# A change to a kernel

A Trainium2 kernel in Tile. Each change is traced through the code before it is run; then its result is given, and at the end why.

## The inputs

From the reference program:

~~~python
D_MODEL = 2048
BATCH = 1
SEQ = 256
DEPTH = 1
GRID_W = 64
CTX_LEN = 256
EPS = 1e-6
N_MOD = 6
ATTN_WIDTH = D_MODEL // 2
ATTN_HEAD_DIM = 64
ATTN_VDIM = 2 * ATTN_HEAD_DIM
ATTN_HEADS = ATTN_WIDTH // ATTN_VDIM
ATTN_QK = ATTN_HEADS * 2 * ATTN_HEAD_DIM
Q_BLOCK = 128
ROPE_BASE = 10000.0
REC_WIDTH = D_MODEL // 2
REC_KDIM = 128
REC_VDIM = 128
REC_HEADS = REC_WIDTH // REC_VDIM
REC_K = REC_HEADS * REC_KDIM
REC_CHUNK = 64
FFN_DIM = 256 * ((8 * D_MODEL // 3 + 255) // 256)
CONV_W = 3
IN_SPLITS = (ATTN_QK, ATTN_WIDTH, REC_K, REC_K, REC_WIDTH,
             ATTN_QK, REC_K, REC_WIDTH, D_MODEL, D_MODEL)
CTX_KV_WIDTH = ATTN_QK + ATTN_WIDTH + 2 * REC_K + REC_WIDTH
IN_WIDTH = CTX_KV_WIDTH + ATTN_QK + REC_K + REC_WIDTH + 2 * D_MODEL
kernel_name = "hybrid_diffattn_hgrn2_convffn_dit"
_first_inputs = setup_inputs
_narrow_inputs = setup_inputs
~~~

The reference program's inputs, by name, type and shape:

~~~text
x: float32 [1, 256, 2048]
c: float32 [1, 2048]
ctx: float32 [1, 256, 2048]
c_ctx: float32 [2048]
w_mod: float32 [1, 2048, 12288]
b_mod: float32 [1, 12288]
norm1_w: float32 [1, 2048]
w_in: float32 [1, 2048, 12288]
lam_q1: float32 [1, 64]
lam_k1: float32 [1, 64]
lam_q2: float32 [1, 64]
lam_k2: float32 [1, 64]
subln_w: float32 [1, 128]
rec_lb: float32 [2, 2, 1024]
rec_gnorm_w: float32 [1, 1024]
w_branch_attn: float32 [1, 1024, 2048]
w_branch_rec: float32 [1, 1024, 2048]
w_out: float32 [1, 2048, 2048]
norm2_w: float32 [1, 2048]
w_up: float32 [1, 2048, 11264]
conv_w: float32 [1, 3, 11264]
conv_b: float32 [1, 11264]
w_down: float32 [1, 5632, 2048]
final_norm_w: float32 [2048]
~~~

## The kernel

This version passes the check below. Parts that the changes do not touch are left out, as marked.

~~~python
from contextlib import ExitStack
import concourse.bass as bass
import concourse.tile as tile
from concourse import mybir
from concourse.masks import make_identity
from concourse._compat import with_exitstack
F32 = mybir.dt.float32
F32R = mybir.dt.float32r
U32 = mybir.dt.uint32
AF = mybir.ActivationFunctionType
ALU = mybir.AluOpType
AX = mybir.AxisListType
PSUM = bass.MemoryType.PSUM
P = 128
D = 2048
T = 256
KT = D // P
EPS = 1e-6
FT = 44
LAM_INIT = 0.8 - 0.6 * 1.0
AK, AV, RFF, RFB, RI, AQ, RQ, RG, GA, GR = 0, 8, 16, 24, 32, 40, 48, 56, 64, 80
GROUP0 = [AK, AV, AK + 1, AV + 1, RFF, RFB, RI]
NB = 10
C1 = 3
BG_ATT0 = 0.5
BG_ATT, BG_REC, BG_MRG = 0.7, 0.1, 0.6
LEVELS = [1, 2, 4, 8, 16, 32, 64, 128]
_COLS = {}
_n = 0
for _name, _w in (("bmod", 96), ("n1w", 16), ("n2w", 16), ("fnw", 16), ("cw", 264), ("cb", 88), ("subw", 1),
                  ("gw", 8), ("lb", 32)):
    _COLS[_name] = (_n, _w)
    _n += _w
NCST = _n
@with_exitstack
def body(ctx, tc, cst_d, sel_d, cb_d, ccol_d, wn_d, xT_d, xc_d, lam_d, rope_d, mask_d, wm_d, wg0_d, win_d, wba_d,
         wbr_d, wout_d, wu0_d, wup_d, wdn_d, out_d):
    nc = tc.nc
    act, dve, pool, pe, dma = nc.scalar, nc.vector, nc.gpsimd, nc.tensor, nc.sync
    cpool = ctx.enter_context(tc.tile_pool(name="cpool", bufs=1))
    stg = ctx.enter_context(tc.tile_pool(name="stg", bufs=1))
    big = ctx.enter_context(tc.tile_pool(name="big", bufs=1))
    acc = ctx.enter_context(tc.tile_pool(name="acc", bufs=3, space=PSUM))
    cst = cpool.tile([P, NCST], F32, name="cst")
    def col(name, i=0, n=1):
        o, w = _COLS[name]
        return cst[:, o + i:o + i + n]
    ident = cpool.tile([P, P], F32, name="ident")
    make_identity(nc, ident)
    ones = cpool.tile([P, P], F32, name="ones")
    pool.memset(ones, 1.0)
    epst = cpool.tile([P, 1], F32, name="epst")
    pool.memset(epst, EPS)
    def stage(src, n):
        raw = stg.tile([P, 1024], F32, tag="raw", name="raw", bufs=4)
        dma.dma_start(raw[:, :n], src)
        hi = stg.tile([P, 1024], F32R, tag="whi", name="whi", bufs=3)
        lo = stg.tile([P, 1024], F32R, tag="wlo", name="wlo", bufs=3)
        with tc.high_priority(offset=400):
            act.copy(hi[:, :n], raw[:, :n])
            dve.tensor_sub(lo[:, :n], raw[:, :n], hi[:, :n].bitcast(F32))
        return hi, lo
    def mm3(ps, wh, wl, xh, xl, first, last):
        pe.matmul(ps, wh, xh, start=first, stop=False)
        pe.matmul(ps, wh, xl, start=False, stop=False)
        pe.matmul(ps, wl, xh, start=False, stop=last)
    flows = []
    bg_rate = [0.0, 0.0]
    depth = [2]
    bgf = [None]
    held, age = [], [2]
    def background_end(least=0):
        while held and held[0][0] >= least:
            _, raw, c_, dst = held.pop(0)
            dve.scalar_tensor_tensor(raw, raw, 1.0, c_, op0=ALU.mult, op1=ALU.mult, accum_out=dst)
    def tick(n):
        for item in held:
# ... lines 78 to 91 left out
    def start(gen):
        flows.append([gen, 0])
        tick(0)
    def drain():
        while flows:
            tick(1)
    def gemm(ps, units, xs):
        k = 0
        for src, n in units:
            hi, lo = stage(src, n)
            for i in range(n // P):
                mm3(ps, hi[:, i * P:(i + 1) * P], lo[:, i * P:(i + 1) * P], xs[k][:, 0], xs[k][:, 1], k == 0,
                    k == len(xs) - 1)
                k += 1
            tick(2)
        assert k == len(xs)
    def gemm2_unit(ps, src, n, xs, k):
        hi, lo = stage(src, n)
        for i in range(n // P):
            c_ = slice(i * P, (i + 1) * P)
            pe.matmul(ps, hi[:, c_], xs[k][:, :, :T], start=k == 0, stop=False)
            pe.matmul(ps[:, :T], lo[:, c_], xs[k][:, 0, :T], start=False, stop=k == len(xs) - 1)
            k += 1
        tick(1)
        return k
    def gemm2(tiles_, xs):
        ks = [0] * len(tiles_)
        for u in range(len(tiles_[0][1])):
            for i, (ps, units) in enumerate(tiles_):
                ks[i] = gemm2_unit(ps, *units[u], xs, ks[i])
        assert all(k == len(xs) for k in ks)
    def fold(dst, ps):
        act.copy(dst, ps[:, :T])
        dve.tensor_add(dst, dst, ps[:, T:])
    modv = cpool.tile([P, 96], F32, name="modv")
    modp = cpool.tile([P, 64, 2], F32, name="modp")
    sel = cpool.tile([P, 2], F32, name="sel")
    hx = [None] * KT
    xpair = [big.tile([P, 2, 512], F32, tag="x1", name=f"xp{i}", bufs=4) for i in range(4)]
    xraw = [xpair[k // 2][:, k % 2] for k in range(8)]
    xraw += [big.tile([P, 512], F32, tag="ar", name=f"xraw{k}", bufs=16) for k in range(8, KT)]
    g0raw = {}
    with ExitStack() as es:
        st = es.enter_context(tc.tile_pool(name="st", bufs=1))
        sps = es.enter_context(tc.tile_pool(name="sps", bufs=1, space=PSUM))
        def bank(name):
            return sps.tile([P, 512], F32, tag="b", name=name, bufs=5)
        ccol = st.tile([P, 2, KT], F32, name="ccol")
        dma.dma_start(ccol, ccol_d)
        csg = st.tile([P, 2, KT], F32, name="csg")
        act.activation(csg, ccol, AF.Sigmoid)
        cz = st.tile([P, KT, 32], F32, name="cz")
        pool.memset(cz, 0.0)
        for v in range(2):
            dve.tensor_mul(cz[:, :, v], ccol[:, v], csg[:, v])
        nraw = {}
        def mm(*args, **kw):
            tc.keep_in_program_order(pe.matmul(*args, **kw))
        def nat_load(q):
            for i in range(4):
                r = st.tile([P, 4, 256], F32, tag="nraw", name="nraw", bufs=NB)
                dma.dma_start(r, wn_d[q, i])
                nraw[q, i] = r
        def nat(q):
            nb = bank("nat")
            for k in range(KT):
                g = k % 4
                mm(nb[32 * g:32 * g + 32, :256], cz[:, k], nraw[q, k // 4][:, k % 4], start=k < 4, stop=k >= KT - 4)
            ns = st.tile([P, 256], F32, tag="ns", name="ns", bufs=2)
            act.copy(ns, nb[:, :256])
            return nb, ns
        def nat_sum(nb, ns):
            for i in range(2):
                mm(nb[:, 256 + 2 * i:258 + 2 * i], ns[:, i * P:(i + 1) * P], sel, start=True, stop=True)
        w1 = st.tile([P, KT, 2], F32, name="w1")
        sh = st.tile([P, KT, 2], F32, name="sh")
        b1 = st.tile([P, KT], F32, name="b1")
        def make_h(k, nb, pin=lambda ins: ins):
            pin(dve.tensor_scalar(w1[:, k], nb[:, 256:258], b1[:, k:k + 1], col("n1w", k), op0=ALU.add,
                                  op1=ALU.mult))
            dve.tensor_scalar(sh[:, k], nb[:, 258:260], col("bmod", k), None, op0=ALU.add)
            hx[k] = big.tile([P, 2, 512], F32R, tag="h", name=f"h{k}", bufs=16)
            hf = st.tile([P, 512], F32, tag="hf", name="hf", bufs=2)
            for v in range(2):
                c_ = slice(v * 256, (v + 1) * 256)
                act.activation(hx[k][:, 0, c_], xraw[k][:, c_], AF.Identity, scale=w1[:, k, v:v + 1],
                               bias=sh[:, k, v:v + 1])
                dve.tensor_scalar(hf[:, c_], xraw[k][:, c_], w1[:, k, v:v + 1], sh[:, k, v:v + 1], op0=ALU.mult,
                                  op1=ALU.add)
            dve.tensor_sub(hx[k][:, 1], hf, hx[k][:, 0].bitcast(F32))
        def k_step(k, tiles_):
            hi, lo = staged[k]
            for i in tiles_:
                c_ = slice(i * P, (i + 1) * P)
                mm(g0[i], hi[:, c_], hx[k][:, 0], start=k == 0, stop=False)
                mm(g0[i], lo[:, c_], hx[k][:, 0], start=False, stop=False)
                mm(g0[i], hi[:, c_], hx[k][:, 1], start=False, stop=k == KT - 1)
        wraw, staged = {}, {}
        def w_load(k):
            wraw[k] = stg.tile([P, 1024], F32, tag="raw", name="raw", bufs=4)
            dma.dma_start(wraw[k][:, :896], wg0_d[k])
        def w_split(k, pin=lambda ins: ins):
            hi = stg.tile([P, 1024], F32R, tag="whi", name="whi", bufs=3)
            lo = stg.tile([P, 1024], F32R, tag="wlo", name="wlo", bufs=3)
            act.copy(hi[:, :896], wraw[k][:, :896])
            pin(dve.tensor_sub(lo[:, :896], wraw[k][:, :896], hi[:, :896].bitcast(F32)))
            staged[k] = hi, lo
        warm0 = st.tile([P, 1], F32, name="warm0")
        act.activation(warm0, epst, AF.Sqrt)
        ssq = bank("ssq")
        for k in range(0, KT, 2):
            sq = big.tile([P, 2, 512], F32, tag="h", name="sq", bufs=16)
            last = k == KT - 2
            if k < 8:
                dma.dma_start(xpair[k // 2], xc_d[:, k:k + 2])
                act.activation(sq, xpair[k // 2], AF.Square)
            else:
                if k == 8:
                    dma.dma_start(sel, sel_d)
                for i in range(2):
                    dma.dma_start(xraw[k + i], xc_d[:, k + i])
                act.activation(sq[:, 0], xraw[k], AF.Square)
                dve.tensor_mul(sq[:, 1], xraw[k + 1], xraw[k + 1])
            if not last:
                dve.tensor_add(sq[:, 0], sq[:, 0], sq[:, 1])
            for i in range(1 + last):
                pe.matmul(ssq, ones, sq[:, i], start=k == 0, stop=last and i == 1)
        nat_load(0)
        w_load(0)
        dma.dma_start(cst, cst_d)
        rstd = st.tile([P, 512], F32, name="rstd")
        act.activation(rstd, ssq, AF.Sqrt, bias=epst, scale=1.0 / D)
        tc.keep_in_program_order(dve.reciprocal(rstd, rstd))
        def scale_x(k):
            if k < KT:
                tc.keep_in_program_order(dve.tensor_mul(xraw[k], xraw[k], rstd))
        scale_x(0)
        g0 = [acc.tile([P, 512], F32, tag="acc", name="acc") for _ in range(3)]
        g0 += [bank("g0") for _ in range(4)]
        for q in range(KT + 1):
            if q + 1 < KT:
                nat_load(q + 1)
                w_load(q + 1)
            if q > 1:
                w_split(q - 1)
            if q == 0:
                tc.keep_in_program_order(dve.tensor_scalar_add(b1, col("bmod", 16, KT), 1.0))
                w_split(0, tc.keep_in_program_order)
            n0, n1 = {1: (3, 4), 2: (2, 4)}.get(q, (0, C1))
            if q > 0:
                k_step(q - 1, range(n0))
            if q < KT:
                nb, ns = nat(q)
            if q > 0:
                k_step(q - 1, range(n0, n1))
            if q < KT:
                with tc.high_priority(offset=600):
                    nat_sum(nb, ns)
                    make_h(q, nb, *([tc.keep_in_program_order] if q == 0 else []))
                if q == 0:
                    scale_x(1)
                scale_x(q + 2)
            if q > 0:
                k_step(q - 1, range(n1, 7))
        g0sb = []
        for i in range(7):
            r = big.tile([P, 512], F32, tag="ar", name=f"g0sb{i}", bufs=16)
            if i % 2:
                dve.tensor_copy(r, g0[i])
            else:
                act.copy(r, g0[i])
            g0raw[GROUP0[i]] = r
        cb = [big.tile([P, 1024], F32, tag="x1", name=f"cb{i}", bufs=4) for i in range(2)]
        sg = big.tile([P, 1024], F32, tag="x1", name="sg", bufs=4)
        for i in range(2):
            dma.dma_start(cb[i], cb_d[:, i * 1024:(i + 1) * 1024])
            tc.keep_in_program_order(act.activation(sg, cb[i], AF.Sigmoid))
            tc.keep_in_program_order(dve.tensor_mul(cb[i], cb[i], sg))
    def in_units(t):
        return [(win_d[t, 0], 1024), (win_d[t, 1], 1024)]
    def in_tile(t):
        if t in g0raw:
            return g0raw[t]
        ps = acc.tile([P, 512], F32, tag="acc", name="acc")
        if t < AQ:
            gemm(ps, in_units(t), hx)
            return ps
        gemm2([(ps, in_units(t))], hx)
        return ps
    def in_tile_early(t):
        ps = in_tile(t)
        r = big.tile([P, 512], F32, tag="ar", name=f"early{t}", bufs=16)
        act.copy(r, ps)
        g0raw[t] = r
    def gates(j, dst):
        for i, base in enumerate((GA, GR)):
            ps = in_tile(base + j)
            fold(dst[:, i], ps)
            act.activation(dst[:, i], dst[:, i], AF.Sigmoid)
        return [dst[:, 0], dst[:, 1]]
    bg = [(t, half) for half in range(2) for t in range(32, 96)]
    with ExitStack() as esa:
        bg_rate[0] = BG_ATT
        lane = [True]
        def background(n):
            for _ in range(n):
                if bg:
                    t, half = bg.pop(0)
                    if lane[0]:
                        raw = big.tile([P, 1024], F32, tag="x1", name="bgraw", bufs=4)
                    else:
                        raw = stg.tile([P, 1024], F32, tag="raw", name="raw", bufs=4)
                    dma.dma_start(raw, wm_d[t - 32, half])
                    held.append([0, raw, cb[half], modp[:, t - 32, half:half + 1]])
        bgf[0] = background
        att = []
        with ExitStack() as es:
            at = es.enter_context(tc.tile_pool(name="at", bufs=1))
            aps = es.enter_context(tc.tile_pool(name="aps", bufs=1, space=PSUM))
            rope = at.tile([P, 2, T], F32, name="rope")
            dma.dma_start(rope, rope_d)
            ls = at.tile([P, 6], F32, name="ls")
            lj = at.tile([P, 64], F32, name="lj")
            lamt = at.tile([P, 256], F32, name="lamt")
# ... lines 316 to 323 left out
            subw = at.tile([P, 1], F32, name="subw")
            dve.tensor_scalar_mul(subw, col("subw"), 1.0 - LAM_INIT)
            shuf = [(i + 16) % 32 for i in range(32)]
            def rope_apply(out, src):
                rot = at.tile([P, T], F32, tag="rot", name="rot", bufs=2)
                dve.stream_shuffle(rot, src, shuf)
                t1 = at.tile([P, T], F32, tag="t1", name="t1", bufs=2)
                pool.tensor_tensor(t1, src, rope[:, 0, :], ALU.mult)
                pool.tensor_tensor(rot, rot, rope[:, 1, :], ALU.mult)
                dve.tensor_add(out, t1, rot)
            def head(h, kT, vr, qT):
                yield 3
                aT = at.tile([P, 2, 4, T], F32R, tag="aT", name="aT", bufs=1)
                prob = []
                def scores(m):
                    z = at.tile([P, 8], F32, tag="z", name="z", bufs=4)
                    pp = []
                    S = aps.tile([P, 2, 512], F32, tag="S", name="S")
                    c_ = slice(m * P, (m + 1) * P)
                    for i, (a, b) in enumerate(((0, 0), (0, 1), (1, 0))):
                        for c in range(2):
                            r_ = slice(64 * c, 64 * c + 64)
                            ins = pe.matmul(S[:, c], qT[r_, a, c_], kT[r_, b], start=i == 0, stop=i == 2)
                            if i or c:
                                tc.keep_in_program_order(ins)
                    dve.reduce_max(z[:, 0:2], S, axis=AX.X)
                    dve.tensor_scalar_mul(z[:, 2:4], z[:, 0:2], -0.125)
                    for c in range(2):
                        p = at.tile([P, 512], F32, tag="p", name="p", bufs=4)
                        act.activation(p, S[:, c], AF.Exp, bias=z[:, 2 + c:3 + c], scale=0.125,
                                       accum_out=z[:, 4 + c:5 + c])
                        pp.append(p)
                    dve.reciprocal(z[:, 6:8], z[:, 4:6])
                    dve.tensor_mul(z[:, 7:8], z[:, 7:8], nlam)
                    dve.tensor_scalar(pp[1], pp[1], z[:, 7:8], None, op0=ALU.mult)
                    dve.scalar_tensor_tensor(pp[0], pp[0], z[:, 6:7], pp[1], op0=ALU.mult, op1=ALU.add)
                    prob.append(pp[0])
                def turn(m):
                    tp = aps.tile([P, 4, P], F32, tag="tp", name="tp", bufs=2)
                    for i in range(4):
                        pe.transpose(tp[:, i], prob[m][:, i * P:(i + 1) * P], ident)
                    c_ = slice(m * P, (m + 1) * P)
                    act.copy(aT[:, 0, :, c_], tp)
                    dve.tensor_sub(aT[:, 1, :, c_], tp, aT[:, 0, :, c_].bitcast(F32))
                scores(0)
                yield 2
                scores(1)
                yield 2
                tp = aps.tile([P, 4, P], F32, tag="tp", name="tp", bufs=2)
                for i in range(4):
                    pe.transpose(tp[:, i], vr[:, i * P:(i + 1) * P], ident)
                vn = at.tile([P, 2, 4, P], F32R, tag="vn", name="vn", bufs=1)
                act.copy(vn[:, 0], tp)
                dve.tensor_sub(vn[:, 1], tp, vn[:, 0].bitcast(F32))
                yield 2
# ... lines 379 to 382 left out
                ops = aps.tile([P, 2, T], F32, tag="o", name="ops")
                for i in range(4):
                    mm3(ops[:, 0], vn[:, 0, i], vn[:, 1, i], aT[:, 0, i], aT[:, 1, i], i == 0, i == 3)
                o = at.tile([P, T], F32, tag="o", name="o", bufs=2)
                act.copy(o, ops[:, 0])
                osq = at.tile([P, T], F32, tag="osq", name="osq")
                act.activation(osq, ops[:, 0], AF.Square)
                yield 2
                pe.matmul(ops[:, 1], ones, osq, start=True, stop=True)
                rs = at.tile([P, 2, T], F32, tag="rs", name="rs")
                act.activation(rs[:, 0], ops[:, 1], AF.Sqrt, bias=epst, scale=1.0 / P)
                dve.reciprocal(rs[:, 1], rs[:, 0])
                dve.scalar_tensor_tensor(o, o, subw, rs[:, 1], op0=ALU.mult, op1=ALU.mult)
                a = big.tile([P, 2, T], F32R, tag="ar", name=f"att{h}", bufs=16)
                act.copy(a[:, 0], o)
                dve.tensor_sub(a[:, 1], o, a[:, 0].bitcast(F32))
                att.append(a)
            for h in range(8):
                bg_rate[0] = BG_ATT0 if h < 2 else BG_ATT
                ks = in_tile(AK + h)
                kf = at.tile([P, 512], F32, tag="kf", name="kf")
                act.copy(kf[:, 256:], ks[:, 256:])
                kr = at.tile([P, T], F32, tag="qkr", name="kr", bufs=2)
                act.copy(kr, ks[:, :256])
                rope_apply(kf[:, :256], kr)
                kT = at.tile([P, 2, 512], F32R, tag="kT", name="kT", bufs=2)
                act.copy(kT[:, 0], kf)
                dve.tensor_sub(kT[:, 1], kf, kT[:, 0].bitcast(F32))
                vs = in_tile(AV + h)
                if AV + h in g0raw:
                    vr = vs
                else:
                    vr = big.tile([P, 512], F32, tag="ar", name="vr", bufs=16)
                    act.copy(vr, vs)
                qs = in_tile(AQ + h)
                qr = at.tile([P, T], F32, tag="qkr", name="qr", bufs=2)
                fold(qr, qs)
                rope_apply(qr, qr)
                qT = at.tile([P, 2, T], F32R, tag="qT", name="qT", bufs=2)
                act.copy(qT[:, 0], qr)
                dve.tensor_sub(qT[:, 1], qr, qT[:, 0].bitcast(F32))
                start(head(h, kT, vr, qT))
# ... lines 425 to 428 left out
        background_end()
        lane[0], age[0] = False, 8
        rraw = [big.tile([P, 4, T], F32, tag="x1", name=f"rraw{i}", bufs=4) for i in range(2)]
        rrstd = cpool.tile([P, T], F32, name="rrstd")
        with ExitStack() as es:
            rt = es.enter_context(tc.tile_pool(name="rt", bufs=1))
            rps = es.enter_context(tc.tile_pool(name="rps", bufs=1, space=PSUM))
            masks = rt.tile([P, 7, P], F32, name="masks")
            dma.dma_start(masks, mask_d)
            onet = ones[:, 0:1].broadcast_to([P, T])
            sqacc = rt.tile([P, T], F32, name="sqacc")
            sqlast = rt.tile([P, T], F32, name="sqlast")
            lb = rt.tile([P, 8, 16], F32, name="lb")
# ... lines 442 to 447 left out
            dve.tensor_add(lb[:, 3], lb[:, 1], lb[:, 2])
            dve.reciprocal(lb[:, 4], lb[:, 3])
            dve.tensor_mul(lb[:, 5], lb[:, 1], lb[:, 4])
            dve.tensor_scalar(lb[:, 6], lb[:, 5], -1.0, 1.0, op0=ALU.mult, op1=ALU.add)
            PLs, PCs = [], []
            for i in range(2):
                t_ = rt.tile([P, 3, T + 1], F32, name=f"PL{i}")
                pool.memset(t_[:, :, 0:1], 0.0)
                PLs.append(t_)
                t_ = rt.tile([P, 2, T + 1], F32, name=f"PC{i}")
                pool.memset(t_[:, :, 0:1], 0.0)
                PCs.append(t_)
            def head(h, kkq, kc, PL, PC, vr):
                q = kkq[:, 2]
                KQ = rt.tile([P, 2, 2, T], F32, tag="KQ", name="KQ")
                act.activation(KQ[:, 0, 0], PC[:, 0, 1:], AF.Exp, bias=PC[:, 0, T:T + 1], scale=-1.0)
                act.activation(KQ[:, 0, 1], PC[:, 1, 0:T], AF.Exp)
                act.activation(KQ[:, 1, 0], PL[:, 1, 1:], AF.Exp)
                act.activation(KQ[:, 1, 1], PL[:, 0, 0:T], AF.Exp, bias=PL[:, 0, T:T + 1], scale=-1.0)
                dve.tensor_mul(KQ[:, 0], KQ[:, 0], kc)
                ksum = rt.tile([P, T], F32, tag="sq", name="ksum")
                pool.tensor_tensor(ksum, kkq[:, 0], kkq[:, 1], ALU.add)
                pool.tensor_tensor(KQ[:, 1], KQ[:, 1], kkq[:, 2:3].broadcast_to([P, 2, T]), ALU.mult)
                flat = PL.rearrange("p d t -> p (d t)")
                W = T + 1
                AL = flat[:, W + 1:W + 1 + 2 * T]
                AR = flat[:, 0:2 * W + 2].rearrange("p (d t) -> p d t", d=2)[:, :, 0:T]
                def level(li):
# ... lines 476 to 481 left out
                    E = big.tile([P, 2, T], F32, tag="ar", name="E", bufs=16)
                    Ev = E.rearrange("p d (n w c) -> p d n w c", w=2, c=c)
                    Lm = kkq[:, 0::2].rearrange("p d (n w c) -> p d n w c", w=2, c=c)[:, :, :, 0]
                    Rm = kkq[:, 1:3].rearrange("p d (n w c) -> p d n w c", w=2, c=c)[:, :, :, 1]
                    eng = pool if li in (3, 5) else dve
                    eng.tensor_tensor(Ev[:, :, :, 0], rl, Lv, ALU.subtract)
                    eng.tensor_tensor(Ev[:, :, :, 1], Rv, rr, ALU.subtract)
                    act.activation(E, E, AF.Exp)
                    eng = pool if li in (2, 4) else dve
                    eng.tensor_tensor(Ev[:, :, :, 0], Ev[:, :, :, 0], Lm, ALU.mult)
                    eng.tensor_tensor(Ev[:, :, :, 1], Ev[:, :, :, 1], Rm, ALU.mult)
                    return E
                yield 1
                tp = rps.tile([P, 4, P], F32, tag="aux", name="tp", bufs=2)
                for i in range(4):
                    pe.transpose(tp[:, i], vr[:, i * P:(i + 1) * P], ident)
                vn = rt.tile([P, 4, P], F32, tag="vn", name="vn", bufs=2)
                act.copy(vn, tp)
                E7 = level(7)
                yield 2 if h in (0, 1, 7) else 1
                kt_ = rps.tile([P, 4, P], F32, tag="aux", name="ktp", bufs=2)
                for i in range(4):
                    pe.transpose(kt_[:, i], KQ[:, 0, i // 2, (i % 2) * P:(i % 2 + 1) * P], ident)
                kn = big.tile([P, 4, P], F32, tag="ar", name="kn", bufs=16)
                act.copy(kn, kt_)
                E = level(0)
                yield 1
                dc = rps.tile([P, 4, P], F32, tag="aux", name="dc", bufs=2)
                pe.matmul(dc[:, 1], E7[:, 0, 0:P], E7[:, 1, P:], start=True, stop=True)
                pe.matmul(dc[:, 2], E7[:, 0, P:], E7[:, 1, 0:P], start=True, stop=True)
                for m in range(2):
                    pe.matmul(dc[:, 3 * m], ksum[:, m * P:(m + 1) * P], q[:, m * P:(m + 1) * P], start=True, stop=True)
                S4 = rt.tile([P, 4, P], F32, tag="S4", name="S4")
                act.copy(S4, dc)
                yield 1
                sp = rps.tile([P, 4, P], F32, tag="aux", name="stp", bufs=2)
                for d in range(2):
                    for i in range(2):
                        pe.matmul(sp[:, d], kn[:, 2 * d + i], vn[:, 2 + i], start=i == 0, stop=i == 1)
                stn = rt.tile([P, 2, P], F32, tag="stn", name="stn", bufs=2)
                act.copy(stn, sp[:, 0:2])
                for li in range(7):
                    En = level(li + 1) if li < 6 else None
                    yield 1
                    lvp = rps.tile([P, 2, P], F32, tag="lv", name="lv", bufs=3)
                    for m in range(2):
                        pe.matmul(lvp[:, m], E[:, 0, m * P:(m + 1) * P], E[:, 1, m * P:(m + 1) * P],
                                  start=True, stop=True)
                    for m in range(2):
                        dve.copy_predicated(out=S4[:, 3 * m], mask=masks[:, li].bitcast(U32), data=lvp[:, m])
                    E = En
                yield 2
                op = rps.tile([P, 4, P], F32, tag="aux", name="op", bufs=2)
                o2 = op[:, 0:2].rearrange("p a b -> p (a b)")
                pe.matmul(o2, stn[:, 0], KQ[:, 1, 0], start=True, stop=False)
                pe.matmul(o2, stn[:, 1], KQ[:, 1, 1], start=False, stop=False)
                pe.matmul(o2, vn[:, 0], S4[:, 0:2].rearrange("p a b -> p (a b)"), start=False, stop=False)
                pe.matmul(o2, vn[:, 1], S4[:, 2:4].rearrange("p a b -> p (a b)"), start=False, stop=True)
                oo = rraw[h // 4][:, h % 4]
                act.copy(oo, o2)
                if h == 7:
                    act.activation(sqlast, o2, AF.Square)
                elif h == 0:
                    pool.tensor_tensor(sqacc, oo, oo, ALU.mult)
                else:
                    sq = rt.tile([P, T], F32, tag="sq", name="sq")
                    pool.tensor_tensor(sq, oo, oo, ALU.mult)
                    pool.tensor_tensor(sqacc, sqacc, sq, ALU.add)
            background(max(0, len(bg) - 64))
            background_end()
            g01 = big.tile([P, 2, 2, T], F32, tag="x1", name="g01", bufs=4)
            depth[0] = 1
            bg_rate[0] = BG_REC
            for h in range(8):
                PL, PC = PLs[h % 2], PCs[h % 2]
                kkq = rt.tile([P, 3, T], F32, tag="kkq", name="kkq", bufs=2)
                kc = rt.tile([P, 2, T], F32, tag="kc", name="kc")
                fq = rt.tile([P, 9, T], F32, tag="f", name="fq")
                f = fq[:, 1:5].rearrange("p (d a) t -> p d (a t)", d=2)
                g = fq[:, 5:9].rearrange("p (d a) t -> p d (a t)", d=2)
                for d in range(2):
                    fs = in_tile((RFF, RFB)[d] + h)
                    act.copy(f[:, d], fs)
                rqs = in_tile(RQ + h)
                fold(kkq[:, 2], rqs)
                act.copy(fq[:, 0], kkq[:, 2])
                act.activation(fq[:, 0:5], fq[:, 0:5], AF.Sigmoid)
                dve.tensor_mul(kkq[:, 2], kkq[:, 2], fq[:, 0])
                for d in range(2):
                    i_ = d * 8 + h
                    dve.tensor_scalar(f[:, d], f[:, d], lb[:, 6, i_:i_ + 1], lb[:, 5, i_:i_ + 1], op0=ALU.mult,
                                      op1=ALU.add)
                pool.tensor_scalar(kkq[:, 0:2], f[:, :, 0:T], -1.0, 1.0, op0=ALU.mult, op1=ALU.add)
                pool.tensor_scalar(kc, f[:, :, T:], -1.0, 1.0, op0=ALU.mult, op1=ALU.add)
                dve.tensor_scalar(g, f, 2.0 ** -62, None, op0=ALU.max)
                dve.tensor_scalar(f, f, 2.0 ** 62, 1.0, op0=ALU.mult, op1=ALU.min)
                act.activation(fq[:, 1:9], fq[:, 1:9], AF.Ln)
                dve.tensor_add(g, g, f)
                for d, dst in ((1, PL[:, 0]), (0, PL[:, 1]), (1, PL[:, 2])):
                    dve.tensor_tensor_scan(dst[:, 1:], onet, g[:, d, 0:T], 0.0, op0=ALU.mult, op1=ALU.add)
                for d in range(2):
                    dve.tensor_tensor_scan(PC[:, d, 1:], onet, g[:, d, T:], 0.0, op0=ALU.mult, op1=ALU.add)
                ri = in_tile(RI + h)
                if RI + h in g0raw:
                    vr = ri
                else:
                    vr = big.tile([P, 512], F32, tag="ar", name="vr", bufs=16)
                    act.copy(vr, ri)
                start(head(h, kkq, kc, PL, PC, vr))
                if h == 0:
                    pre = [gates(j, g01[:, j]) for j in range(2)]
            rg8 = rt.tile([P, 9, T], F32, tag="f", name="rgs")
            rgs = [rg8[:, 4 * i:4 * i + 4] for i in range(2)]
            for h in range(8):
                ps = in_tile(RG + h)
                s = rgs[h // 4][:, h % 4]
                t_ = rt.tile([P, T], F32, tag="rg", name="rg")
                fold(t_, ps)
                act.activation(s, t_, AF.Sigmoid)
                pool.tensor_tensor(s, t_, s, ALU.mult)
            drain()
            sp = rps.tile([P, 4, P], F32, tag="aux", name="sp", bufs=2)
            s2 = sp[:, 0:2].rearrange("p a b -> p (a b)")
            pe.matmul(s2, ones, sqacc, start=True, stop=False)
            pe.matmul(s2, ones, sqlast, start=False, stop=True)
            act.activation(rrstd, s2, AF.Sqrt, bias=epst, scale=1.0 / 1024)
            dve.reciprocal(rrstd, rrstd)
            rec = []
            for h in range(8):
                s = rgs[h // 4][:, h % 4]
                dve.scalar_tensor_tensor(s, rraw[h // 4][:, h % 4], col("gw", h), s, op0=ALU.mult, op1=ALU.mult)
                r = big.tile([P, 2, T], F32R, tag="ar", name=f"rec{h}", bufs=16)
                act.copy(r[:, 0], s)
                dve.tensor_sub(r[:, 1], s, r[:, 0].bitcast(F32))
                rec.append(r)
    et = ctx.enter_context(tc.tile_pool(name="et", bufs=1))
    mps = ctx.enter_context(tc.tile_pool(name="mps", bufs=1, space=PSUM))
    def acc5():
        return mps.tile([P, 512], F32, tag="m", name="macc", bufs=4)
    x1 = []
    def residual_load(i):
        t_ = big.tile([P, 4, T], F32, tag="x1", name=f"x1_{i}", bufs=4)
        dma.dma_start(t_, xT_d[:, 4 * i:4 * i + 4])
        x1.append(t_)
    def mod_sum(a, b):
        dve.tensor_add(modv[:, a:b], modp[:, a - 32:b - 32, 0], modp[:, a - 32:b - 32, 1])
        dve.tensor_add(modv[:, a:b], modv[:, a:b], col("bmod", a, b - a))
    background_end()
    lane[0], age[0] = True, 3
    bg_rate[0] = BG_MRG
    y = []
    for j in range(KT):
# ... lines 634 to 641 left out
        if j + 2 < KT:
            pre.append(gates(j + 2, et.tile([P, 2, T], F32, tag="gate", name="gate", bufs=3)))
        pa = acc5()
        gemm2([(pa, [(wba_d[j], 1024)])], att)
        t1 = et.tile([P, T], F32, tag="e2", name="t1", bufs=4)
# ... lines 647 to 651 left out
        t2 = et.tile([P, T], F32, tag="e2", name="t2", bufs=4)
# ... lines 653 to 655 left out
        yy = et.tile([P, 2, T], F32R, tag="y", name=f"y{j}", bufs=16)
        act.copy(yy[:, 0], t2)
        dve.tensor_sub(yy[:, 1], t2, yy[:, 0].bitcast(F32))
        y.append(yy)
    warm = et.tile([P, 1], F32, name="warm")
    tc.keep_in_program_order(act.activation(warm, epst, AF.Sqrt))
    def residual(j, ps, gcol, sqs):
        xj = x1[j // 4][:, j % 4]
        for n in range(2):
            dve.scalar_tensor_tensor(xj, ps[:, n * T:(n + 1) * T], modv[:, gcol + j:gcol + j + 1], xj, op0=ALU.mult,
                                     op1=ALU.add)
        if j == 0:
            act.activation(sqs, xj, AF.Square)
            return sqs
        sq = et.tile([P, T], F32, tag="e1", name="sq", bufs=2)
        if j < KT - 1:
            act.activation(sq, xj, AF.Square)
            pool.tensor_tensor(sqs, sqs, sq, ALU.add)
        else:
            dve.tensor_mul(sq, xj, xj)
        return sq
    def stat(name, sqs, sq):
        ss = mps.tile([P, T], F32, tag="ss", name=name)
        pe.matmul(ss, ones, sqs, start=True, stop=False)
        pe.matmul(ss, ones, sq, start=False, stop=True)
        return ss
    bg_rate[0] = 0.0
    mod_sum(32, 96)
    w2 = cpool.tile([P, KT], F32, name="w2")
    dve.scalar_tensor_tensor(w2, modv[:, 64:80], 1.0, col("n2w", 0, 16), op0=ALU.add, op1=ALU.mult)
    sqs = et.tile([P, T], F32, tag="sqs", name="sqs2")
    xw = []
    def unscaled(k):
        xk = x1[k // 4][:, k % 4]
        w_ = big.tile([P, 2, T + 2], F32R, tag="h", name=f"xw{k}", bufs=16)
        wh, wl = w_[:, 0], w_[:, 1]
        act.activation(wh[:, :T], xk, AF.Identity, scale=w2[:, k:k + 1])
        act.copy(wh[:, T:], modv[:, 48 + k:49 + k].broadcast_to([P, 2]))
        dve.scalar_tensor_tensor(wl[:, :T], xk, w2[:, k:k + 1], wh[:, :T].bitcast(F32), op0=ALU.mult,
                                 op1=ALU.subtract)
        dve.tensor_sub(wl[:, T:], modv[:, 48 + k:49 + k].broadcast_to([P, 2]), wh[:, T:].bitcast(F32))
        xw.append((wh, wl))
    for j in range(KT):
# ... lines 699 to 704 left out
        ps = pair[j % 2][0]
        sq = residual(j, ps, 32, sqs)
        if j >= 10:
            for k in range(len(xw), min(j, 3 * (j - 9))):
# ... lines 709 to 711 left out
    first = [acc.tile([P, 512], F32, tag="acc", name="acc") for _ in range(3)] + [acc5()]
    for k in range(0, KT, 2):
        hi, lo = stage(wu0_d[k // 2], 1024)
# ... lines 715 to 719 left out
    rs2 = et.tile([P, T], F32, tag="rs2", name="rs2")
    act.activation(rs2, ssq2, AF.Sqrt, bias=epst, scale=1.0 / D)
    dve.reciprocal(rs2, rs2)
    h2 = []
    for k in range(KT):
        t2 = et.tile([P, T], F32, tag="e2", name="t2", bufs=4)
        dve.scalar_tensor_tensor(t2, x1[k // 4][:, k % 4], w2[:, k:k + 1], rs2, op0=ALU.mult, op1=ALU.mult)
        hk = big.tile([P, 2, T], F32R, tag="ar", name=f"h2_{k}", bufs=16)
# ... lines 728 to 732 left out
    for j in range(FT):
        cs = []
        for s in range(2):
# ... lines 736 to 746 left out
            t_ = et.tile([P, T], F32, tag="e2", name="t_", bufs=4)
            if j < 2:
                bcol = et.tile([P, 1], F32, tag="bcol", name="bcol", bufs=2)
# ... lines 750 to 754 left out
            u = et.tile([P, T], F32, tag=f"u{s}", name="u", bufs=2)
# ... lines 756 to 760 left out
        sg = et.tile([P, T], F32, tag="e1", name="sg", bufs=2)
# ... lines 762 to 764 left out
        if j < 32:
            if j % 2 == 0:
                fp = big.tile([P, 2, 2, T], F32R, tag="h", name=f"f{j}", bufs=16)
            fj = fp[:, j % 2]
        else:
            fj = et.tile([P, 2, T], F32R, tag="y", name=f"f{j}", bufs=16)
# ... lines 771 to 773 left out
    sqs = et.tile([P, T], F32, tag="sqs", name="sqs3")
# ... lines 775 to 779 left out
        sq = residual(j, ps, 80, sqs)
        xj = x1[j // 4][:, j % 4]
        pool.tensor_scalar(xj, xj, col("fnw", j), None, op0=ALU.mult)
    s3 = [acc.tile([P, 512], F32, tag="acc", name="s3") for _ in range(2)]
    for part in (sqs, sq):
        for m in range(2):
            pe.matmul(s3[m][:, 0:1], part[:, m * P:(m + 1) * P], ones[:, 0:1], start=part is sqs, stop=part is sq)
    r3 = et.tile([P, 2], F32, tag="r3", name="r3")
# ... lines 788 to 790 left out
    rs3 = acc.tile([P, 512], F32, tag="acc", name="rs3")
    for m in range(2):
        dg = et.tile([P, P], F32, tag="e2", name="dg", bufs=4)
        dve.tensor_scalar(dg, ident, r3[:, m:m + 1], None, op0=ALU.mult)
        pe.matmul(rs3[:, m * P:(m + 1) * P], ones, dg, start=True, stop=True)
    rs3c = et.tile([P, T], F32, tag="rs2", name="rs3c")
    act.copy(rs3c, rs3[:, :T])
    def finish(eng, i, rs):
        xi = x1[i // 2][:, 2 * (i % 2):2 * (i % 2) + 2]
        tc.keep_in_program_order(eng.tensor_tensor(xi, xi, rs[:, None, :T].broadcast_to([P, 2, T]), ALU.mult))
        tc.keep_in_program_order(dma.dma_start(out_d[:, 2 * i:2 * i + 2], xi))
# ... lines 802 to 807 left out
_INS = ["cst", "sel", "cb", "ccol", "wn", "xT", "xc", "lam", "rope", "mask", "wm", "wg0", "win", "wba", "wbr", "wout", "wu0", "wup", "wdn"]
def _layout(np, x, c, ctx, c_ctx, w_mod, b_mod, norm1_w, w_in, lam_q1, lam_k1, lam_q2, lam_k2, subln_w, rec_lb,
            rec_gnorm_w, w_branch_attn, w_branch_rec, w_out, norm2_w, w_up, conv_w, conv_b, w_down, final_norm_w):
    A = {k: np.ascontiguousarray(np.asarray(v)) for k, v in locals().items() if k != "np"}
    def vec(v):
        return v.reshape(-1, P).T
    def tiles(w):
        k, n = w.shape
        return np.ascontiguousarray(w.reshape(k // P, P, n // P, P).transpose(2, 1, 0, 3)).reshape(n // P, P, k)
    def halves(w):
        t = tiles(w)
        return np.ascontiguousarray(t.reshape(t.shape[0], P, 2, 1024).transpose(0, 2, 1, 3))
# ... lines 820 to 826 left out
    ccol = np.stack([A["c"][0], A["c_ctx"]]).reshape(2, KT, P).transpose(2, 0, 1)
# ... lines 828 to 832 left out
    def tok(a):
        return a[0].T.reshape(KT, P, T).transpose(1, 0, 2)
# ... lines 835 to 845 left out
    g0 = np.concatenate([wi[:, g * P:(g + 1) * P] for g in GROUP0], axis=1).reshape(KT, P, 7 * P)
# ... lines 847 to 855 left out
def kernel(**inputs):
# ... lines 857 to 862 left out
    for name in _INS:
        a = arrays[name]
        feed[f"in_{name}"] = a
        args.append(nc.dram_tensor(f"in_{name}", a.shape, mybir.dt.from_np(a.dtype), kind="ExternalInput").ap())
    args.append(nc.dram_tensor("out_0", (P, KT, T), F32, kind="ExternalOutput").ap())
# ... lines 868 to 873 left out
~~~

## The check

Each version is built for the chip and then run in the instruction-level simulator with its race detector on. The run must end, and the outputs must be finite and agree with the reference within bounds. A version can fail by a data race, a semaphore race, a deadlock, NaN or inf, wrong values, a read of memory that it has not written, or a refusal by the build. The simulator fills memory that was never written with NaN and refuses most reads of bytes that still belong to an earlier tile. Tile gives a tile its slot at its first write; tiles of one tag take their slots in the order in which the code first writes them, while other ready work may be reordered; a deadlock over slots is found when the kernel is built. The race detector takes semaphore waits and drains, with what follows from them, as order. Queue order serves between TensorE's matmuls and transposes, except in the row-tile case below; on another engine it does not order a compute instruction's write after an earlier compute instruction's read, whatever the distance. It also counts as data races, when nothing orders them, two engines on one PSUM bank and 32-partition quadrant, reads included; two matmuls from different row tiles of one tiling mode into one bank and quadrant; and two Pool instructions in which different Q7 cores both read or both write the same 16 partitions, the cores being counted from each operand's start partition. A wait on an engine's compute instruction covers its earlier compute instructions. Most reads of SBUF or PSUM bytes last written under another tensor's name are refused, padding included.

## Change 1, to the kernel above

~~~diff
--- before.py
+++ after.py
@@ -139,7 +139,7 @@
         ccol = st.tile([P, 2, KT], F32, name="ccol")
         dma.dma_start(ccol, ccol_d)
         csg = st.tile([P, 2, KT], F32, name="csg")
-        act.activation(csg, ccol, AF.Sigmoid)
+        tc.keep_in_program_order(act.activation(csg, ccol, AF.Sigmoid))
         cz = st.tile([P, KT, 32], F32, name="cz")
         pool.memset(cz, 0.0)
         for v in range(2):
@@ -152,13 +152,17 @@
                 r = st.tile([P, 4, 256], F32, tag="nraw", name="nraw", bufs=NB)
                 dma.dma_start(r, wn_d[q, i])
                 nraw[q, i] = r
-        def nat(q):
+        def nat(q, between=lambda: None):
             nb = bank("nat")
             for k in range(KT):
                 g = k % 4
+                if k == KT // 2:
+                    between()
                 mm(nb[32 * g:32 * g + 32, :256], cz[:, k], nraw[q, k // 4][:, k % 4], start=k < 4, stop=k >= KT - 4)
             ns = st.tile([P, 256], F32, tag="ns", name="ns", bufs=2)
-            act.copy(ns, nb[:, :256])
+            ins = act.copy(ns, nb[:, :256])
+            if q == 0:
+                tc.keep_in_program_order(ins)
             return nb, ns
         def nat_sum(nb, ns):
             for i in range(2):
@@ -166,7 +170,8 @@
         w1 = st.tile([P, KT, 2], F32, name="w1")
         sh = st.tile([P, KT, 2], F32, name="sh")
         b1 = st.tile([P, KT], F32, name="b1")
-        def make_h(k, nb, pin=lambda ins: ins):
+        def make_h(k, nb, first=False):
+            pin = tc.keep_in_program_order if first else lambda ins: ins
             pin(dve.tensor_scalar(w1[:, k], nb[:, 256:258], b1[:, k:k + 1], col("n1w", k), op0=ALU.add,
                                   op1=ALU.mult))
             dve.tensor_scalar(sh[:, k], nb[:, 258:260], col("bmod", k), None, op0=ALU.add)
@@ -176,16 +181,19 @@
                 c_ = slice(v * 256, (v + 1) * 256)
                 act.activation(hx[k][:, 0, c_], xraw[k][:, c_], AF.Identity, scale=w1[:, k, v:v + 1],
                                bias=sh[:, k, v:v + 1])
-                dve.tensor_scalar(hf[:, c_], xraw[k][:, c_], w1[:, k, v:v + 1], sh[:, k, v:v + 1], op0=ALU.mult,
-                                  op1=ALU.add)
-            dve.tensor_sub(hx[k][:, 1], hf, hx[k][:, 0].bitcast(F32))
+                pin(dve.tensor_scalar(hf[:, c_], xraw[k][:, c_], w1[:, k, v:v + 1], sh[:, k, v:v + 1], op0=ALU.mult,
+                                      op1=ALU.add))
+            if first:
+                w_split(0, pin)
+            pin(dve.tensor_sub(hx[k][:, 1], hf, hx[k][:, 0].bitcast(F32)))
         def k_step(k, tiles_):
             hi, lo = staged[k]
-            for i in tiles_:
-                c_ = slice(i * P, (i + 1) * P)
-                mm(g0[i], hi[:, c_], hx[k][:, 0], start=k == 0, stop=False)
-                mm(g0[i], lo[:, c_], hx[k][:, 0], start=False, stop=False)
-                mm(g0[i], hi[:, c_], hx[k][:, 1], start=False, stop=k == KT - 1)
+            three = [(hi, 0), (lo, 0), (hi, 1)]
+            for n, i in [(n, i) for n in range(3) for i in tiles_] if k == 0 else [(n, i) for i in tiles_
+                                                                                   for n in range(3)]:
+                w_, part = three[n]
+                mm(g0[i], w_[:, i * P:(i + 1) * P], hx[k][:, part], start=k == 0 and n == 0,
+                   stop=k == KT - 1 and n == 2)
         wraw, staged = {}, {}
         def w_load(k):
             wraw[k] = stg.tile([P, 1024], F32, tag="raw", name="raw", bufs=4)
@@ -193,39 +201,51 @@
         def w_split(k, pin=lambda ins: ins):
             hi = stg.tile([P, 1024], F32R, tag="whi", name="whi", bufs=3)
             lo = stg.tile([P, 1024], F32R, tag="wlo", name="wlo", bufs=3)
-            act.copy(hi[:, :896], wraw[k][:, :896])
+            pin(act.copy(hi[:, :896], wraw[k][:, :896]))
             pin(dve.tensor_sub(lo[:, :896], wraw[k][:, :896], hi[:, :896].bitcast(F32)))
             staged[k] = hi, lo
         warm0 = st.tile([P, 1], F32, name="warm0")
-        act.activation(warm0, epst, AF.Sqrt)
-        ssq = bank("ssq")
+        tc.keep_in_program_order(act.activation(warm0, epst, AF.Sqrt))
+        total, parts = None, []
         for k in range(0, KT, 2):
             sq = big.tile([P, 2, 512], F32, tag="h", name="sq", bufs=16)
-            last = k == KT - 2
             if k < 8:
                 dma.dma_start(xpair[k // 2], xc_d[:, k:k + 2])
-                act.activation(sq, xpair[k // 2], AF.Square)
+                tc.keep_in_program_order(act.activation(sq, xpair[k // 2], AF.Square))
             else:
                 if k == 8:
                     dma.dma_start(sel, sel_d)
                 for i in range(2):
                     dma.dma_start(xraw[k + i], xc_d[:, k + i])
-                act.activation(sq[:, 0], xraw[k], AF.Square)
-                dve.tensor_mul(sq[:, 1], xraw[k + 1], xraw[k + 1])
-            if not last:
-                dve.tensor_add(sq[:, 0], sq[:, 0], sq[:, 1])
-            for i in range(1 + last):
-                pe.matmul(ssq, ones, sq[:, i], start=k == 0, stop=last and i == 1)
+                    tc.keep_in_program_order(act.activation(sq[:, i], xraw[k + i], AF.Square))
+            if k == KT - 2:
+                parts = [total, sq[:, 0], sq[:, 1]]
+                continue
+            dve.tensor_add(sq[:, 0], sq[:, 0], sq[:, 1])
+            if total is not None:
+                dve.tensor_add(sq[:, 0], sq[:, 0], total)
+            total = sq[:, 0]
         nat_load(0)
         w_load(0)
         dma.dma_start(cst, cst_d)
+        ssq, bc = bank("ssq"), bank("bc")
+        for m in range(4):
+            for i, part in enumerate(parts):
+                mm(ssq[:, m:m + 1], part[:, m * P:(m + 1) * P], ones[:, 0:1], start=i == 0, stop=i == 2)
+        r4 = st.tile([P, 4], F32, name="r4")
+        act.activation(r4, ssq[:, 0:4], AF.Sqrt, bias=epst, scale=1.0 / D)
+        tc.keep_in_program_order(dve.reciprocal(r4, r4))
         rstd = st.tile([P, 512], F32, name="rstd")
-        act.activation(rstd, ssq, AF.Sqrt, bias=epst, scale=1.0 / D)
-        tc.keep_in_program_order(dve.reciprocal(rstd, rstd))
+        def spread():
+            dg = st.tile([P, 512], F32, tag="hf", name="dg", bufs=2)
+            for m in range(4):
+                c_ = slice(m * P, (m + 1) * P)
+                tc.keep_in_program_order(dve.tensor_scalar(dg[:, c_], ident, r4[:, m:m + 1], None, op0=ALU.mult))
+                mm(bc[:, c_], ones, dg[:, c_], start=True, stop=True)
+            tc.keep_in_program_order(act.copy(rstd, bc))
         def scale_x(k):
             if k < KT:
                 tc.keep_in_program_order(dve.tensor_mul(xraw[k], xraw[k], rstd))
-        scale_x(0)
         g0 = [acc.tile([P, 512], F32, tag="acc", name="acc") for _ in range(3)]
         g0 += [bank("g0") for _ in range(4)]
         for q in range(KT + 1):
@@ -234,20 +254,20 @@
                 w_load(q + 1)
             if q > 1:
                 w_split(q - 1)
-            if q == 0:
-                tc.keep_in_program_order(dve.tensor_scalar_add(b1, col("bmod", 16, KT), 1.0))
-                w_split(0, tc.keep_in_program_order)
-            n0, n1 = {1: (3, 4), 2: (2, 4)}.get(q, (0, C1))
+            n0, n1 = {1: (5, 6), 2: (2, 4)}.get(q, (0, C1))
             if q > 0:
                 k_step(q - 1, range(n0))
             if q < KT:
-                nb, ns = nat(q)
+                nb, ns = nat(q, *([spread] if q == 0 else []))
+            if q == 0:
+                scale_x(0)
+                tc.keep_in_program_order(dve.tensor_scalar_add(b1, col("bmod", 16, KT), 1.0))
             if q > 0:
                 k_step(q - 1, range(n0, n1))
             if q < KT:
                 with tc.high_priority(offset=600):
                     nat_sum(nb, ns)
-                    make_h(q, nb, *([tc.keep_in_program_order] if q == 0 else []))
+                    make_h(q, nb, q == 0)
                 if q == 0:
                     scale_x(1)
                 scale_x(q + 2)
~~~

### Trace

1. The diff, hunk by hunk.
   - The `csg` Sigmoid gets a program-order pin.
   - `nat` gains a `between` callback at k = 8 and a pin on the first `ns` copy.
   - `make_h` takes `first`, pins more Vector work and calls `w_split(0)` inside.
   - `k_step` uses a table of three products, product-major for k = 0.
   - `w_split` pins its ScalarE copy as well.
   - The squares move to ScalarE and add into a running `total`. `ssq` now has four columns, and new are `bc` (tag `b`), `r4` [P,4] and `dg` (tag `hf`).
   - `scale_x(0)`, `b1` and `w_split(0)` move, and the first split of tiles becomes (5, 6).

2. Sum of squares. At k = 0, `sq[:, 0]` becomes x0²+x1² and is `total`. At k = 2 the old `total` is added. At k = 12 `total` covers chunks 0 to 13. At k = 14, `parts = [total, sq[:, 0], sq[:, 1]]` adds chunks 14 and 15. No chunk is lost or doubled. For k ≥ 8 both halves are written by the Square inside `for i in range(2)`, so the halves are complete before `tensor_add`.

3. The `ssq` matmuls. `part[:, m * P:(m + 1) * P]` is [128,128] stationary and `ones[:, 0:1]` is [128,1] moving. Column m then holds, in partition p, the sum for token 128m+p. Does `start` for m = 1 damage column 0? The Trainium skill (PSUM) states that `first_mm` clears the bits of the whole bank and keeps the data. Column 0 has had its three matmuls by then, since i is the inner loop and `mm` pins the order. Column 0 stays intact.

4. `r4` and the broadcast. The Sqrt reads `ssq[:, 0:4]`, all four written, with scale 1/D and bias `epst`; the reciprocal is in place. `dg[:, c_]` is `ident` times `r4[:, m]`, a diagonal. `ones.T @ dg` puts r4[j, m] in column 128m+j of every partition. That is the old `rstd` layout for 512 tokens. Off-diagonal zeros times finite values stay zero. All 512 columns of `dg`, `bc` and `rstd` are written before they are read. `ident` is written by `make_identity` at the top, and Tile supplies the wait.

5. Interleaving `bc` into `nat(0)`. `nb` accumulates in four 32-partition quadrants with `start=k < 4`. The callback runs after k = 7, when each quadrant has two of four products. The `bc` matmuls use `start=True` four times. Is their bank the same as that of `nb`? Both tiles are live, and each fills a bank, so they hold different slots; the clearing reaches only the `bc` bank. The matmuls at k = 8 to 15 still accumulate, with `stop` at k ≥ 12. All use K = 128, so no two row tiles meet.

6. Slots of tag `b`, five of them, in first-write order: `ssq` 0, `nat`(0) 1, `bc` 2. At q = 1, `k_step(0, range(5))` writes three `acc` tiles, then g0[3] in 3 and g0[4] in 4. `nat(1)` is sixth and takes slot 0, free after the `r4` Sqrt. g0[5] takes the slot of `nat`(0) or `bc`; the first is free after `w1` and `sh` read 256:260, the second after the `rstd` copy. Both come before hx[0] is finished or at least do not depend on g0. g0[6] takes the other. `nat(2)` needs the slot of `nat`(1), whose readers depend on `nat_sum(1)`, written earlier on TensorE. At q = 15 the same single slot rotates, with four held by g0. With `acc` 3 the banks total 8. No cycle appears.

7. Pinned order as a cycle question.
   - TensorE: `ssq`, `nat(0)` 0 to 7, `bc` four, `nat(0)` 8 to 15, `nat_sum(0)`.
   - VectorE: reciprocal, four `dg`, `scale_x(0)`, `b1`, `w1(0)`, `hf` twice, `lo` split, `hx` low part, `scale_x(1)`, `scale_x(2)`.
   - ScalarE: Sigmoid, `warm0`, squares, `rstd`, `ns`, `hi` copy.
   
   `scale_x(0)` needs `rstd`, which needs `bc`, which needs `dg`, all earlier. `w1(0)` needs `nat_sum(0)`, which needs `ns`, behind `rstd` on ScalarE. The `lo` split needs the `hi` copy, which needs `wraw[0]`. The unpinned `r4` Sqrt and hx activations have producers that precede them. Every arrow points forward.

8. Names. `w_split` and `wraw` are defined after `make_h` but before its first call. `staged[0]` is set at q = 0 and used at q = 1; `w_split(q - 1)` begins at q = 2 with k = 1, so no chunk is split twice. `b1` is written before `w1(0)` reads it, and `cst` arrives by its DMA.

9. Rotating buffers. `dg` is the first `hf` tile of two, same 2 KiB; hf(0) takes the second and hf(1) waits for the `bc` matmuls, already behind. Tag `h` has 8 `sq` tiles and 16 hx tiles over 16 slots; hx[8] needs the first `sq`, whose last reader is an add in the chain. `nraw` and `raw` are loaded at the same points, and nat(0) frees its four before nat(1) needs nothing beyond tiles 5 to 8.

10. `k_step`. For k = 0 and tiles 0 to 4 the order is five hi·hi, five lo·hi, five hi·lo. Each tile has its own bank, so its `start` at n = 0 touches no other group. For q = 2 the ranges are 0–1, 2–3, 4–6; for q = 1 they are 0–4, 5, 6. All seven are covered. `stop` falls at k = 15, n = 2. The product pairs equal the old ones.

11. Space, since this stage is near the limit of about 208 KiB. cpool 5168, stg 40960, big 16384+32768+65792, and st 128+128+2048+40960+2048+128+128+64+4+2048+4096 = 51780. The sum without padding is 212852, which already counts `rrstd` and `w2`, created later. `r4` adds 16, giving 212868, or 32 if padded, 212884. Padding every tile to 32 bytes would make the old kernel 213216, over the limit, unless the later cpool tiles are not counted; then 1088 bytes return and the new tile fits too. Both readings leave room.

12. Bank conflicts. ScalarE reads `ssq` and `bc` after all their matmuls, as tile dependencies, while TensorE works in the `nat` bank. ScalarE's `ns` copy and the later `nat_sum` into the same bank are ordered through `ns`. The Vector writes `dg` columns disjoint from those TensorE is reading. Operands are legal: Pool touches no PSUM, and VectorE takes SBUF with a [P,1] scalar.

13. Forecast. The riskiest new access is `mm(bc[:, c_], ones, dg[:, c_], start=True, stop=True)` in the middle of an open `nat` group, closed by the separate `bank("bc")` tile. The narrow point left is the space margin of step 11, which the 16-byte tile does not exhaust. No fault is found, so a pass is expected.

Verdict before the run: it passes the check (chance of passing: 90 in 100).

### Result

The version passed the check.

## Why change 1 passed

A near version read memory that it had not written, or went out of bounds:

~~~text
RuntimeError: Attempt to read data for sbuf tensor rstd_185 (id: 46) accessed memory that's uninitialized
~~~

From that version to this one:

~~~diff
--- before.py
+++ after.py
@@ -161,5 +161,7 @@
                 mm(nb[32 * g:32 * g + 32, :256], cz[:, k], nraw[q, k // 4][:, k % 4], start=k < 4, stop=k >= KT - 4)
             ns = st.tile([P, 256], F32, tag="ns", name="ns", bufs=2)
-            act.copy(ns, nb[:, :256])
+            ins = act.copy(ns, nb[:, :256])
+            if q == 0:
+                tc.keep_in_program_order(ins)
             return nb, ns
         def nat_sum(nb, ns):
@@ -200,5 +202,5 @@
             hi = stg.tile([P, 1024], F32R, tag="whi", name="whi", bufs=3)
             lo = stg.tile([P, 1024], F32R, tag="wlo", name="wlo", bufs=3)
-            act.copy(hi[:, :896], wraw[k][:, :896])
+            pin(act.copy(hi[:, :896], wraw[k][:, :896]))
             pin(dve.tensor_sub(lo[:, :896], wraw[k][:, :896], hi[:, :896].bitcast(F32)))
             staged[k] = hi, lo
@@ -241,5 +243,5 @@
                 tc.keep_in_program_order(dve.tensor_scalar(dg[:, c_], ident, r4[:, m:m + 1], None, op0=ALU.mult))
                 mm(bc[:, c_], ones, dg[:, c_], start=True, stop=True)
-            act.copy(rstd, bc)
+            tc.keep_in_program_order(act.copy(rstd, bc))
         def scale_x(k):
             if k < KT:
@@ -253,7 +255,4 @@
             if q > 1:
                 w_split(q - 1)
-            if q == 0:
-                scale_x(0)
-                tc.keep_in_program_order(dve.tensor_scalar_add(b1, col("bmod", 16, KT), 1.0))
             n0, n1 = {1: (5, 6), 2: (2, 4)}.get(q, (0, C1))
             if q > 0:
@@ -261,4 +260,7 @@
             if q < KT:
                 nb, ns = nat(q, *([spread] if q == 0 else []))
+            if q == 0:
+                scale_x(0)
+                tc.keep_in_program_order(dve.tensor_scalar_add(b1, col("bmod", 16, KT), 1.0))
             if q > 0:
                 k_step(q - 1, range(n0, n1))
~~~

The place most easily broken is the first `scale_x(0)`. It calls `dve.tensor_mul(xraw[k], xraw[k], rstd)`, and `rstd` is no longer written where it is declared. Its only writer is `act.copy(rstd, bc)` inside `spread`, which runs as `between()` half-way through `nat(0)`.

In this version `scale_x(0)` stands after `nb, ns = nat(q, *([spread] if q == 0 else []))`. The copy is therefore traced first, and Tile makes the multiply wait for it.

The near version called `scale_x(0)` before that `nat` call. No earlier write of `rstd` existed for Tile to order it after, so the multiply read never-written bytes. The message names exactly that tensor: `rstd_185`, uninitialized. Tile derives a dependency from accesses already traced, so a read placed before its producer gets no wait. The check supplies the refusal.

The pins on the `ns`, `hi` and `rstd` copies also differ. They only fix order and cannot supply the missing write, so they do not explain the message.

The other risk, `bc` matmuls with `start=True` inside the open `nat` group, is closed by the separate `bank("bc")`. The PSUM page of the Trainium skill limits the clearing to the bank written.

On a chip. No chip run of this version is shown, and a pass in the simulator leaves that open.

The trace in hindsight. The forecast was right. Step 7 decided it: "`scale_x(0)` needs `rstd`, which needs `bc`, which needs `dg`, all earlier"; step 4 adds that all 512 columns are written before use. Step 11 is false in several places. For tag `h`, "65792" should be 16 × 4096 = 65536. "The sum without padding is 212852" should be 212596, or 212612 with `r4`. "213216, over the limit" should be 212704 with each tile padded to 32 bytes, and 212736 with `r4`, still under the limit of about 212,800. No exemption for later cpool tiles was needed; that reading was a guess. The pass settles that the space suffices and that the slots of tag `b` form no cycle in the build.

To carry over. When a buffer's write moves into a callback or helper run in mid-loop, check that every reader is traced after the call that runs it, the first iteration's reader above all, since pins do not create a missing producer.
